# A change to a kernel

A Trainium2 kernel in raw Bass. Each change is traced through the code before it is run; then its result is given, and at the end why.

## The inputs

From the reference program:

~~~python
D_MODEL = 1024
BATCH = 1
SEQ = 256
DEPTH = 2
N_HEADS_A = 8
HEAD_DIM_A = 64
D_A = N_HEADS_A * HEAD_DIM_A
ATTN_PATTERNS = ((128, 1), (512, 4), (2048, 16))
ATTN_BLOCK = 128
NUM_BUCKETS = 32
MAX_DISTANCE = 2048
N_HEADS_M = 4
HEAD_DIM_M = 128
D_M = N_HEADS_M * HEAD_DIM_M
CONV_K = 4
MLSTM_CHUNK = 128
P_IN = 3 * D_A + 2 * D_M
D_FF = 2816
N_EXPERTS = 8
TOP_K = 2
D_FF_E = 3584
N_DENSE = (DEPTH + 1) // 2
N_MOE = DEPTH // 2
ALPHA = (2.0 * DEPTH) ** 0.25
BETA = (8.0 * DEPTH) ** -0.25
LN_EPS = 1e-5
CONV_CH = D_MODEL // 4
CONV_WIDTH = 31
MOBA_HEADS = 4
MOBA_HEAD_DIM = D_MODEL // 16
MOBA_WIDTH = MOBA_HEADS * MOBA_HEAD_DIM
MOBA_BLOCK = 256
MOBA_TOPK = 3
MOBA_Q_CHUNK = 64
GLA_HEADS = 4
GLA_WIDTH = D_MODEL // 2
GLA_DV = GLA_WIDTH // GLA_HEADS
GLA_DK = GLA_DV // 2
GLA_GATE_RANK = 16
GLA_TAU = 16.0
GLA_CHUNK = 32
MIX_WIDTH = CONV_CH + MOBA_WIDTH + GLA_WIDTH
FFN_CONV_WIDTH = 3
NORM_EPS = 1e-6
NEG_INF = -1e30
COL_A = 2 * CONV_CH
COL_B = 3 * MOBA_WIDTH
def setup_inputs(seed=0):
    out = dict(first_inputs(seed))
    for name, value in second_inputs(seed + 1).items():
        if name != "x":
            out[name + "_2"] = value
    return out
def setup_inputs(seed=0):
    import zlib
    import numpy as np
    out = dict(_drawn_inputs(seed))
    spreads = {}
    factors = {'b_gate': 8.0,
     'conv_b': 2.947,
     'm_norm_g': 6.485,
     'router_b': 7.921,
     'conv_b_2': 2.705,
     'conv_ln_b_2': 6.216,
     'gla_gate_b_2': 2.734,
     'ffn_conv_b_2': 3.057}
    for name, (base, spread) in spreads.items():
        noise = np.random.default_rng([zlib.crc32(name.encode()), seed]).standard_normal(out[name].shape)
        drawn = base * np.exp(spread * noise) if base else spread * noise
        out[name] = __import__('jax').numpy.asarray(drawn.astype(out[name].dtype))
    for name, factor in factors.items():
        out[name] = (out[name] * factor).astype(out[name].dtype)
    return out
~~~

## The kernel

This version passes the check below. Parts that the changes do not touch are left out, as marked.

~~~python
from contextlib import ExitStack
import numpy as np
import concourse.bass as bass
from concourse import mybir
ALU = mybir.AluOpType
ACT = mybir.ActivationFunctionType
F32 = mybir.dt.float32
F32R = mybir.dt.float32r
BF16 = mybir.dt.bfloat16
I32 = mybir.dt.int32
AX_X = mybir.AxisListType.X
P = 128
TT = 2
S = TT * P
D = 1024
KC = D // P
HALF = 512
NEG = -1e30
ALPHA = 4.0 ** 0.25
# ... lines 20 to 23 left out
HM, HDM = 4, 128
# ... lines 25 to 28 left out
E_N, D_FF_E = 8, 3584
# ... lines 30 to 33 left out
GCH = 32
# ... lines 35 to 44 left out
MOE_STEPS = D_FF_E // HALF
# ... lines 46 to 50 left out
MOE_UNIT0 = LAYER1_UNITS + MIX1_UNITS
# ... lines 52 to 62 stand in the diff
MERGE_UNITS = tuple((kind, c) for kind, n in (("ga", 4), ("gm", 4), ("a", 2), ("m", 2)) for c in range(n))
# ... lines 64 to 75 left out
OUT2_ROWS = (2, 3, 1, 0)
# ... lines 77 to 83 stand in the diff
BUCKET_W = 384
def constants():
    parts = {}
    def put(name, value):
        parts[name] = np.ascontiguousarray(np.broadcast_to(value, (P, np.shape(value)[-1] if np.ndim(value) else P)),
                                           dtype=np.float32)
# ... lines 90 to 100 left out
    put("causal", np.where(dist >= 0, 0.0, NEG))
    put("glamask", (p // GCH == j // GCH) & (p <= j))
# ... lines 103 to 108 stand in the diff
    exact = BUCKETS // 2
    log_b = exact + (np.log(np.maximum(u, exact).astype(np.float32) / exact) / np.log(2048 / exact)
# ... lines 111 to 116 left out
class Count:
    def __init__(self, const, terms=()):
        self.const, self.terms = const, tuple(terms)
    def __add__(self, n):
        if isinstance(n, Count):
            return Count(self.const + n.const, self.terms + n.terms)
        return Count(self.const + n, self.terms)
    def __mul__(self, n):
        return Count(self.const * n, [(r, k * n) for r, k in self.terms])
    def loop(self, register, step):
        if isinstance(register, int):
            return Count(self.const + register * step, self.terms)
        return Count(self.const, self.terms + ((register, step),))
    def value(self, scale=1, plus=0):
        out = self.const * scale + plus
        for register, k in self.terms:
            out = register * (k * scale) + out
        return out
    def turns(self, ring):
        assert all(k % ring == 0 for _, k in self.terms)
        return Count(self.const // ring, [(r, k // ring) for r, k in self.terms])
# ... lines 138 to 145 left out
def spread(ap, axis, n):
    ap = ap.unsqueeze(axis)
    shape = list(ap.shape)
    shape[axis] = n
    return ap.to_broadcast(shape)
def build(nc, A, out):
    ctx = ExitStack()
    with ctx:
# ... lines 154 to 160 stand in the diff
        w_lo = sb("w_lo", [P, SPL, UW], F32R)
        x = sb("x", [P, TT, D])
# ... lines 163 to 174 left out
        stat = sb("stat", [P, 256])
# ... lines 176 to 181 left out
        K = {}
        def const_tile(name, group, scope=None):
# ... lines 184 to 190 left out
        ident, ones = K["ident"], K["ones"]
        with ExitStack() as b1:
# ... lines 193 to 240 left out
            with ExitStack() as s:
# ... lines 242 to 244 left out
                hT_lo = sb("hT_lo", [P, 2, 2, S], F32R, scope=s)
# ... lines 246 to 263 stand in the diff
            with ExitStack() as s:
# ... lines 265 to 306 left out
        ps = ctx.enter_context(nc.psum_tensor("ps", [P, 8, HALF], F32))
# ... lines 308 to 312 left out
        def bank(b, *shape):
            n = int(np.prod(shape))
            v = ps[:, b:b + -(-n // HALF), :].rearrange("p b n -> p (b n)")[:, 0:n]
            if len(shape) == 2:
                v = v.rearrange("p (a b) -> p a b", a=shape[0])
            if len(shape) == 3:
                v = v.rearrange("p (a b c) -> p a b c", a=shape[0], b=shape[1])
            return v
# ... lines 321 to 323 left out
        def _(sp):
            def load(u, src, width):
                slot = u.const % RAW
                sp.wait_ge(S_.lo_ready, u.value(plus=1))
                dst = raw[:, slot, 0:width].rearrange("p (k n) -> p k n", k=src.shape[1])
                sp.dma_start(dst, src).then_inc(raw_landed[slot], 16)
            def columns(w, c0, n):
                return w.rearrange("(k p) n -> p k n", p=P)[:, :, c0:c0 + n]
            def feed_forward(u, w13, w2, steps):
# ... lines 333 to 341 left out
                pairs = (steps - 1) // 2
# ... lines 343 to 359 left out
            def expert_step(item, e, before, j):
                _, at = moe_step(item, j)
                for i in range(2):
                    load(at + i, expert_up(e, j, 0, i), UW)
                for i in range(2):
# ... lines 365 to 370 stand in the diff
                    for j in range(EARLY, MOE_STEPS):
                        expert_step(item, e, e, j)
# ... lines 373 to 378 stand in the diff
            sp.dma_start(onehot_sb[:], A["onehot"]).then_inc(S_.table_loaded, 16)
            sp.dma_start(relrow[:], A["rel_bias"]).then_inc(S_.table_loaded, 16)
            sp.dma_start(x[:], A["x"][0].rearrange("(t p) d -> p t d", p=P)).then_inc(S_.x_loaded, 16)
            for L in range(2):
                u = Count(0).loop(L, LAYER1_UNITS)
                w_in, w_gate = A["w_in"][L], A["w_gate"][L]
                for n, c in enumerate(IN1_COLS):
# ... lines 386 to 392 left out
                    if (L, n) == (0, 3):
                        sp.dma_start(cst_init[:], A["const3"]).then_inc(S_.start_loaded, 16)
                        sp.dma_start(cst1[:], A["const1"]).then_inc(S_.start_loaded, 16)
# ... lines 396 to 411 left out
            sp.wait_ge(S_.extra_ready, 1)
            extra = sp.value_load(extra_sb[0:1, 0:1], min_val=0, max_val=1)
            with sp.If(extra == 1):
# ... lines 415 to 420 stand in the diff
            for i in range(2):
                load(block2_units(extra) + (i - 2), expert_down(E_N - 1, MOE_STEPS - 1, i), UW)
# ... lines 423 to 430 left out
            for h in range(2):
                sp.wait_ge(S_.result_ready, h + 1)
                sp.dma_start(out[0].rearrange("(t p) d -> p t d", p=P)[:, :, h * HALF:(h + 1) * HALF],
                             xn[:, :, h * HALF:(h + 1) * HALF]).then_inc(S_.result_stored, 16)
            sp.wait_ge(S_.result_stored, 32)
        @block.gpsimd
        def _(pool):
# ... lines 438 to 443 left out
            pool.dma_start(bias_rows.rearrange("(h n) -> h n", h=HA), bvec[:]).then_inc(S_.rows_stored, 16)
            pool.wait_ge(S_.rows_stored, 16)
            for L in range(2):
# ... lines 447 to 464 left out
                    pool.wait_ge(S_.conv1_done, 1)
                pool.dma_start(norm_gb[:, 0, :], over(A["ln_g"][L, 0], D)).then_inc(S_.norm_loaded, 16)
                pool.dma_start(norm_gb[:, 1, :], over(A["ln_b"][L, 0], D)).then_inc(S_.norm_loaded, 16)
                if L == 0:
                    column = lambda dst, v: pool.dma_start(dst, v.rearrange("(c p) -> p c", p=P), allow_slow_non_contiguous=True)                        .then_inc(S_.beta_loaded, 16)
                    for n, v in enumerate((A["ln_b"][0, 0], A["ln_b"][0, 1], A["ln_b"][1, 0])):
                        column(beta(n), v)
                    for l in range(2):
# ... lines 473 to 475 left out
                if L:
                    pool.dma_start(x_rows.rearrange("(t p) d -> p t d", p=P), x[:]).then_inc(S_.rows_stored, 16)
                pool.dma_start(norm_gb[:, 0, :], over(A["ln_g"][L, 1], D)).then_inc(S_.norm_loaded, 16)
                pool.dma_start(norm_gb[:, 1, :], over(A["ln_b"][L, 1], D)).then_inc(S_.norm_loaded, 16)
# ... lines 480 to 483 left out
            extra = pool.value_load(extra_sb[0:1, 0:1], min_val=0, max_val=1)
            with pool.Fori(0, extra * E_N + (E_N - 1)) as e:
                pool.wait_ge(S_.token_ready, Count(0).loop(e, 1).value(plus=1))
# ... lines 487 to 492 stand in the diff
                pool.wait_ge(S_.xn_ready, L * 4 + 12)
# ... lines 494 to 521 left out
            pool.dma_start(norm_gb[:, 0, :], over(A["final_g_2"], D)).then_inc(S_.norm2_loaded, 16)
        @block.tensor
        def _(pe):
# ... lines 525 to 589 left out
            def feed_forward(u, steps, count, hh, hl, sig, xT):
# ... lines 591 to 615 left out
                pairs = (steps - 1) // 2
# ... lines 617 to 659 left out
            def mixer1(L, u):
# ... lines 661 to 703 left out
                def scores(tile, h, b, col):
                    rows = slice(64 * (h % 2), 64 * (h % 2) + 64)
# ... lines 706 to 843 left out
            def router():
                for k in range(KC):
                    if k % 2 == 0:
                        pe.wait_ge(S_.xT_lo_ready, 12 + (9 + k // 2))
# ... lines 848 to 859 stand in the diff
                for t in range(TT):
                    m = pe.matmul(ps[:, 7, 0:8], ones, chosen[:, t], start=t == 0, stop=t == TT - 1)
                m.then_inc(S_.slots_psum, 1)
            def experts():
# ... lines 864 to 871 left out
                def token_sums(item):
                    pe.wait_ge(S_.pick_ready, item.value(plus=1))
                    for t in range(TT):
                        m = pe.matmul(ps[:, 0, 0:1], pick[:, t, :], K["token"][:, t:t + 1], start=t == 0, stop=t == TT - 1)
                    m.then_inc(S_.token_psum, 1)
# ... lines 877 to 882 left out
                def up(at, b, tokens=None):
                    for i in range(2):
                        w = unit_parts(at + i, 4, HALF)
                        if tokens is not None:
                            pe.wait_ge(S_.xg_lo_ready, tokens.value(2, 1 + i))
# ... lines 888 to 896 left out
                def down_half(w, i, h, first, last, buf=0):
                    hT = [v[:, buf].rearrange("p c n -> p (c n)") for v in (hT_hi, hT_lo)]
                    for c in range(2):
                        m = product(ps[:, 4 + h, :], [v[:, (2 * i + c) * P:(2 * i + c + 1) * P] for v in hT],
                                    [v[:, c, h * HALF:(h + 1) * HALF] for v in w], first and (i, c) == (0, 0), last and (i, c) == (1, 1))
                    return m
# ... lines 903 to 911 left out
                def last_down(at, n):
                    pe.wait_ge(S_.heT_lo_ready, n.value(plus=1))
                    w = [unit_parts(at, 2, D)]
# ... lines 915 to 921 stand in the diff
                    pe.wait_ge(S_.silue_ready, n.value(plus=1))
                    up(at, 6, item if j == 0 else None)
                    hidden_T(n + -1)
                    up(at + 2, 2)
# ... lines 926 to 987 stand in the diff
# ... lines 988 to 1014 left out
                def within_chunks():
                    pe.wait_ge(S_.qkg_ready, L + 1)
# ... lines 1017 to 1029 stand in the diff
                    for n in range(NCH - 1):
                        rows = slice(GCH * (n % 4), GCH * (n % 4) + GCH)
                        for c in range(2):
                            for half in range(2):
# ... lines 1034 to 1040 stand in the diff
                        rows = slice(64 * (h % 2), 64 * (h % 2) + 64)
                        m = pe.matmul(ps[:, banks[h % 2], (h // 2) * n:(h // 2) * n + n], qbT[rows, h // 2, tile * P:(tile + 1) * P],
                                      kbT[rows, h // 2, 0:n], start=True, stop=True)
                    m.then_inc(S_.scores2, 1)
                def gla_out(heads):
                    for h in heads:
                        rows = slice(64 * (h % 2), 64 * (h % 2) + 64)
# ... lines 1048 to 1146 left out
            extra = pe.value_load(extra_sb[0:1, 0:1], min_val=0, max_val=1)
# ... lines 1148 to 1152 left out
        def _(act):
# ... lines 1154 to 1158 left out
            def used(u):
                act.wait_ge(S_.unit_used, u.value(plus=SPL + 1))
# ... lines 1161 to 1199 left out
            def feed_forward(u, steps, count, hh, sig, gated, lead):
                def step(j, at, odd, dyn, first=False, led=False):
                    if not first:
                        if not led:
                            split(at + 1)
                        split(at + 2)
                    gated(at, odd, dyn, [at + (2 if first else 3)] + ([at + 3] if first and lead else []))
                    act.wait_ge(sig["h_ready"], dyn.value(plus=3))
                    act.activation(hh[:, odd], sig["h"][:, odd].rearrange("p (c n) -> p c n", c=2), ACT.Copy)\
                       .then_inc(sig["h_hi_ready"], 1)
                step(0, u, 0, count, True)
                pairs = (steps - 1) // 2
# ... lines 1212 to 1235 left out
            def mixer1(L, u):
# ... lines 1237 to 1309 left out
                def pT_pair(pair):
                    for h in (2 * pair, 2 * pair + 1):
# ... lines 1312 to 1314 left out
                        act.activation(pT1[:, h % 2], bank(3 + h % 2, 3, P), ACT.Copy).then_inc(S_.pT1_ready, 1)
# ... lines 1316 to 1345 left out
                for b in range(4):
                    act.wait_ge(S_.merged_ready, L * 4 + b + 1)
                    act.activation(xT_hi[:, 2 * b:2 * b + 2, :], ga[:, 2 * b:2 * b + 2, :], ACT.Copy).then_inc(S_.xT_hi_ready, 1)
# ... lines 1349 to 1354 left out
                x_parts(L * 8 + 4, 0, beta(2 * L))
# ... lines 1356 to 1364 stand in the diff
                        act.wait_ge(S_.xg_psum, item.value(2, b + 1))
                        act.activation(xg_hi[:, 4 * b:4 * b + 4, :], bank(b, 4, P), ACT.Copy).then_inc(S_.xg_hi_ready, 1)
# ... lines 1367 to 1369 left out
                def hidden_part(n, buf=0):
                    act.wait_ge(S_.heT_psum, n.value(plus=1))
# ... lines 1372 to 1378 stand in the diff
                    split(at + 2)
                    if j == 1 and follows:
                        expert_out(at + -1)
                    split(at + 3)
                    split(at + 4)
# ... lines 1384 to 1398 stand in the diff
                split(Count(MOE_UNIT0 + 4))
                for j in range(1, EARLY):
                    step(Count(0), j, False)
                act.wait_ge(S_.extra_ready, 1)
                extra = act.value_load(extra_sb[0:1, 0:1], min_val=0, max_val=1)
# ... lines 1404 to 1410 left out
                for j in range(EARLY, MOE_STEPS):
                    step(item, j, leads=False)
                n, at = moe_step(item + 1, 0)
                hidden_part(n + -1, 1)
                split(at + 1)
# ... lines 1416 to 1425 stand in the diff
                x_parts(L * 8 + 16, 4, scale=gain(2 * L))
# ... lines 1427 to 1438 left out
                act.activation(cols2[:], ps[:, 7, 0:252], ACT.Copy).then_inc(S_.p2_cols_ready, 1)
                act.wait_ge(S_.g16_psum, L + 1)
                act.activation(gT[:], ps[0:16, 6, 0:S], ACT.Copy).then_inc(S_.g16_ready, 1)
# ... lines 1442 to 1459 left out
                act.activation(cumT[:], cumT[:], ACT.Exp, scale=1.0 / TAU).then_inc(S_.gexp_ready, 1)
# ... lines 1461 to 1467 stand in the diff
                m.then_inc(S_.kd_ready, 1)
# ... lines 1469 to 1482 left out
                def pT_pair(pair):
                    for h in (2 * pair, 2 * pair + 1):
# ... lines 1485 to 1487 left out
                        act.activation(pT2[:, h % 2], bank(2 + h % 2, 3, P), ACT.Copy).then_inc(S_.pT2_ready, 1)
# ... lines 1489 to 1512 left out
                act.activation(yA_hi[:, 0:2, :], cvT[:], ACT.Copy).then_inc(S_.yT2_hi_ready, 1)
# ... lines 1514 to 1518 left out
            act.activation(stat[:, 0:1], ones[:, 0:1], ACT.Copy).then_inc(S_.hi_ready, RAW)
            act.wait_ge(S_.bvec_psum, 1)
            act.activation(bvec[:], ps[0:HA, 0, 0:BUCKET_W], ACT.Copy).then_inc(S_.bvec_ready, 1)
# ... lines 1522 to 1530 left out
            extra = act.value_load(extra_sb[0:1, 0:1], min_val=0, max_val=1)
# ... lines 1532 to 1540 left out
        def _(dve):
# ... lines 1542 to 1545 left out
            def used(u):
                dve.wait_ge(S_.unit_used, u.value(plus=SPL + 1))
# ... lines 1548 to 1575 left out
            def col(a, n=1):
                return stat[:, a:a + n]
# ... lines 1578 to 1648 left out
            def feed_forward(u, steps, count, hh, hl, sig, hidden, lead):
                def step(at, odd, dyn, first=False, led=False):
                    if not first:
                        if not led:
                            split(at + 1)
                        split(at + 2)
                    hidden(at, odd, dyn, [at + (2 if first else 3)] + ([at + 3] if first and lead else []))
                    dve.wait_ge(sig["h_hi_ready"], dyn.value(plus=1))
                    dve.tensor_tensor(hl[:, odd], sig["h"][:, odd].rearrange("p (c n) -> p c n", c=2),
                                      hh[:, odd].bitcast(F32), ALU.subtract).then_inc(sig["h_lo_ready"], 1)
                step(u, 0, count, True)
                pairs = (steps - 1) // 2
# ... lines 1661 to 1687 left out
            def mixer1(L, u):
# ... lines 1689 to 1748 left out
                dve.scalar_tensor_tensor(wt0[:, :, 0:P], mu[:, :, 0:P], -1.0, spread(K["future"], 1, HM), ALU.mult, ALU.add)
                dve.scalar_tensor_tensor(wt1[:], mu[:, :, P:S], -1.0, spread(K["future"], 1, HM), ALU.mult, ALU.add)\
# ... lines 1751 to 1776 left out
                pairs = [(t, h) for t in range(TT) for h in range(HM)]
# ... lines 1778 to 1816 left out
                for m_, (kind, c) in enumerate(MERGE_UNITS):
# ... lines 1818 to 1834 left out
                    if kind == "m":
                        for half in range(2):
# ... lines 1837 to 1844 left out
                            dve.tensor_tensor(ga[:, q, :], ga[:, q, :], gm[:, q, :], ALU.add).then_inc(S_.merged_ready, 1)
# ... lines 1846 to 1867 left out
            def router():
# ... lines 1869 to 1872 left out
                pairs = [cmp2[:, i].rearrange("p t (e j) -> p t e j", e=E_N) for i in range(2)]
                dve.tensor_tensor(pairs[0], other, own, ALU.is_gt)
                dve.tensor_tensor(pairs[1], other, own, ALU.is_equal)
# ... lines 1876 to 1888 stand in the diff
                dve.tensor_tensor(rt[:, 3], rt[:, 1], bank(5, TT, E_N), ALU.mult)
# ... lines 1890 to 1893 left out
                    m = dve.tensor_scalar(pick[:, t, :], K["iota"], slot_of[:, t, 0:1], None, ALU.is_equal)
# ... lines 1895 to 1898 left out
                dve.tensor_scalar(extra_sb[:], stat[0:1, 102:103], float(P), 1.0, ALU.is_gt, ALU.mult).then_inc(S_.extra_ready, 1)
                dve.tensor_scalar(slot_of[:, :, E_N:2 * E_N], slot_of[:, :, 0:E_N], float(P), None, ALU.subtract)
                dve.memset(slot_of[:, :, 2 * E_N:], -1.0)
                dve.memset(gate_of[:, :, 2 * E_N:], 0.0)
# ... lines 1903 to 1909 stand in the diff
                dve.drain()
                dve.reciprocal(col(100, 2), col(100, 2))
                dve.drain()
                dve.tensor_tensor(rt[:, 0], rt[:, 0], spread(col(100, 2), 2, E_N), ALU.mult)
# ... lines 1914 to 1921 stand in the diff
                    for t in range(TT):
                        m = dve.tensor_scalar(pick[:, t, :], K["iota"], slot_of[:, t, bass.ds(at, 1)], None, ALU.is_equal)
                    m.then_inc(S_.pick_ready, 1)
                def tokens(item):
                    for b in range(2):
                        dve.wait_ge(S_.xg_hi_ready, item.value(2, b + 1))
                        dve.tensor_tensor(xg_lo[:, 4 * b:4 * b + 4, :], bank(b, 4, P), xg_hi[:, 4 * b:4 * b + 4, :].bitcast(F32),
                                          ALU.subtract).then_inc(S_.xg_lo_ready, 1)
# ... lines 1930 to 1932 left out
                def hidden_part(n, buf=0):
# ... lines 1934 to 1948 stand in the diff
                        split(at + 1)
                    if j == MOE_STEPS - 1 and leads:
# ... lines 1951 to 1974 stand in the diff
                    split(Count(MOE_UNIT0 + n))
                dve.wait_ge(S_.silue_ready, 2)
# ... lines 1977 to 1982 stand in the diff
                    for j in range(EARLY, MOE_STEPS):
                        step(item, j)
# ... lines 1985 to 1987 left out
                for j in range(EARLY, MOE_STEPS):
                    step(item, j, leads=False)
                n, at = moe_step(item + 1, 0)
                hidden_part(n + -1, 1)
# ... lines 1992 to 2002 stand in the diff
                    half_stats(t, h)
            def mixer2(L, u):
# ... lines 2005 to 2047 left out
                dve.tensor_tensor(w16_lo[:], w16[:], w16_hi[:].bitcast(F32), ALU.subtract).then_inc(S_.w16_split, 1)
# ... lines 2049 to 2080 left out
                dve.drain()
# ... lines 2082 to 2088 stand in the diff
                ahead(5)
# ... lines 2090 to 2096 stand in the diff
                        if n == 0:
                            m = dve.tensor_copy(st8[:, 1, c, :], step)
# ... lines 2099 to 2123 left out
                dve.scalar_tensor_tensor(col(96, 8), var, RMS_EPS, col(104, 8), ALU.add, ALU.add).then_inc(S_.sqrt2_in, 1)
# ... lines 2125 to 2143 left out
                dve.tensor_tensor(cvT[:], cvT[:], conv_part[:], ALU.add).then_inc(S_.conv_ready, 1)
# ... lines 2145 to 2234 left out
            extra = dve.value_load(extra_sb[0:1, 0:1], min_val=0, max_val=1)
# ... lines 2236 to 2261 left out
    A = {name: nc.dram_tensor(f"in_{name}", a.shape, mybir.dt.from_np(a.dtype), kind="ExternalInput").ap()
         for name, a in arrays.items()}
# ... lines 2264 to 2267 left out
~~~

## The check

Each version is built for the chip and then run in the instruction-level simulator with its race detector on. The run must end, and the outputs must be finite and agree with the reference within bounds. A version can fail by a data race, a semaphore race, a deadlock, NaN or inf, wrong values, a read of memory that it has not written, or a refusal by the build. The simulator fills memory that was never written with NaN and refuses most reads of bytes that still belong to an earlier tile. The race detector takes semaphore waits and drains, with what follows from them, as order. Queue order serves between TensorE's matmuls and transposes, except in the row-tile case below; on another engine it does not order a compute instruction's write after an earlier compute instruction's read, whatever the distance. It also counts as data races, when nothing orders them, two engines on one PSUM bank and 32-partition quadrant, reads included; two matmuls from different row tiles of one tiling mode into one bank and quadrant; and two Pool instructions in which different Q7 cores both read or both write the same 16 partitions, the cores being counted from each operand's start partition. A wait on an engine's compute instruction covers its earlier compute instructions. Most reads of SBUF or PSUM bytes last written under another tensor's name are refused, padding included.

## Change 1, to the kernel above

~~~diff
--- before.py
+++ after.py
@@ -52,11 +52,9 @@
 BLOCK2_UNIT0 = 2 * MIX1_UNITS + STEP * DENSE_STEPS + E_N * EXPERT_UNITS
 assert LAYER1_UNITS % RAW == 0 and LAYER2_UNITS % RAW == 0 and EXPERT_UNITS % RAW == 0
 EARLY = 5
-PUT_STEP, DISPATCH_STEP = 4, 5
-SCATTERED = {1: (0,), 2: (1, 2), 3: (3,)}
+STORE_STEP, PICK_STEP = 2, 5
 QUARTERS = ((0, 0), (0, 1), (1, 0), (1, 1))
 NORM_ORDER = ((0, 0), (1, 0), (0, 1), (1, 1))
-QUARTER_BANKS = (0, 1, 3, 0)
 def moe_step(item, j):
     n = item * MOE_STEPS + j
     return n, n * EXPERT_STEP + (MOE_UNIT0 - 2)
@@ -77,7 +75,7 @@
 OUT2_BANKS = (1, 2, 5, 6)
 GATE_COL = 2304
 CONST = {"ident": P, "ones": P}
-CONST1 = {"before": P, "future": P, "iota": P, "lower": E_N * E_N, "token": TT}
+CONST1 = {"before": P, "future": P, "iota": P, "lower": E_N * E_N, "token": TT, "outrow": 2 * E_N}
 CONST2 = {"glamask": P, "reset": S, "causal": S}
 CONST_INIT = {"winmask": S, "flip": P}
 GROUPS = (CONST, CONST1, CONST2, CONST_INIT)
@@ -103,6 +101,7 @@
     put("reset", np.broadcast_to((np.arange(S) % GCH != 0), (P, S)))
     put("iota", np.broadcast_to(j, (P, P)))
     put("token", p + P * np.arange(TT)[None, :])
+    put("outrow", S + P * np.arange(2 * E_N))
     e = np.arange(E_N)
     put("lower", np.broadcast_to((e[None, :] < e[:, None]).reshape(1, -1), (P, E_N * E_N)))
     u = np.maximum(S - 1 - np.arange(BUCKET_W), 0)
@@ -154,7 +153,8 @@
         def sb(name, shape, dt=F32, scope=None):
             return (scope or ctx).enter_context(nc.sbuf_tensor(name, shape, dt))
         S_ = Signals(nc, ctx)
-        x_rows = nc.dram_tensor("x_rows", (S, D), F32, kind="Internal").ap()
+        rows = nc.dram_tensor("rows", (S + 2 * E_N * P, D), F32, kind="Internal").ap()
+        x_rows, out_rows = rows[0:S], rows[S:].rearrange("(i p) d -> i p d", p=P)
         bias_rows = nc.dram_tensor("bias_rows", (HA * BUCKET_W,), F32, kind="Internal").ap()
         raw = sb("raw", [P, RAW, UW])
         w_hi = sb("w_hi", [P, SPL, UW], F32R)
@@ -246,18 +246,21 @@
                 slot_of = sb("slot_of", [P, TT, 2 * E_N + 1], scope=s)
                 gate_of = sb("gate_of", [P, TT, 2 * E_N + 1], scope=s)
                 pick = sb("pick", [P, TT, P], scope=s)
-                put = sb("put", [P, TT, P], F32R, scope=s)
+                put = sb("put", [P, TT, P], scope=s)
                 xg_hi = sb("xg_hi", [P, KC, P], F32R, scope=s)
                 xg_lo = sb("xg_lo", [P, KC, P], F32R, scope=s)
-                eo_hi = sb("eo_hi", [P, D], F32R, scope=s)
-                eo_lo = sb("eo_lo", [P, D], F32R, scope=s)
+                eo = sb("eo", [P, D], scope=s)
+                er = sb("er", [P, D], scope=s)
                 y_sum = sb("y_sum", [P, TT, D], scope=s)
                 xr = sb("xr", [P, D], scope=s)
                 token_of = sb("token_of", [P, 1], I32, scope=s)
+                share = sb("share", [P, 2, TT], scope=s)
+                which = sb("which", [P, 2, TT], I32, scope=s)
                 lg8 = sb("lg8", [E_N, S], scope=s)
                 lg = sb("lg", [P, TT, E_N], scope=s)
                 cmp2 = sb("cmp2", [P, 2, TT, E_N * E_N], scope=s)
                 rt = sb("rt", [P, 6, TT, E_N], scope=s)
+                valid, vals, same = [cmp2[:, 0, :, 2 * E_N * i:2 * E_N * (i + 1)] for i in range(3)]
         with ExitStack() as b2:
             cst2 = const_tile("cst2", CONST2, b2)
             cols2 = sb("cols2", [P, 252], scope=b2)
@@ -365,6 +368,9 @@
                     load(at + (2 + i), expert_up(e, j, 1, i), UW)
                 for i in range(2):
                     load(at + (4 + i), expert_down(before, (j - 1) % MOE_STEPS, i), UW)
+            def store_out(item, rows_of):
+                sp.wait_ge(S_.eo_ready, item.value(plus=2))
+                sp.dma_start(rows_of, eo[:]).then_inc(S_.eo_stored, 16)
             def expert_pass(item0):
                 with sp.Fori(0, E_N - 1) as e:
                     item = Count(item0).loop(e, 1)
@@ -373,6 +379,8 @@
                     expert_step(item + 1, e + 1, e, 0)
                     for j in range(1, EARLY):
                         expert_step(item + 1, e + 1, e + 1, j)
+                        if j == STORE_STEP:
+                            store_out(item, out_rows[item0:item0 + E_N][e])
                 for j in range(EARLY, MOE_STEPS):
                     expert_step(Count(item0 + E_N - 1), E_N - 1, E_N - 1, j)
             sp.dma_start(cst[:], A["const0"]).then_inc(S_.ident_loaded, 16)
@@ -415,6 +423,8 @@
                 expert_step(Count(E_N), 0, E_N - 1, 0)
                 for j in range(1, EARLY):
                     expert_step(Count(E_N), 0, 0, j)
+                    if j == STORE_STEP:
+                        store_out(Count(E_N - 1), out_rows[E_N - 1])
                 expert_pass(E_N)
             with sp.Else():
                 sp.nop()
@@ -487,6 +497,27 @@
                 pool.sem_inc(S_.gather_begun, 1)
                 pool.wait_ge(S_.rows_stored, 32)
                 pool.indirect_dma_start(xr[:], None, x_rows, bass.IndirectOffsetOnAxis(token_of[:], 0)).then_inc(S_.rows_gathered, 16)
+            pool.tensor_scalar(y_sum[:], x[:], ALPHA, None, ALU.mult)
+            pool.wait_ge(S_.eo_stored, Count(E_N - 1).loop(extra, E_N).value(16))
+            pool.sem_inc(S_.gather_begun, 1)
+            pool.wait_ge(S_.which_ready, 1)
+            pairs = [(t, i) for t in range(TT) for i in range(2)]
+            into = [(xr, er)[i] for _, i in pairs]
+            def gather(q):
+                t, i = pairs[q]
+                pool.indirect_dma_start(into[q][:], None, rows, bass.IndirectOffsetOnAxis(which[:, i, t:t + 1], 0))\
+                    .then_inc(S_.outs_gathered, 16)
+            gather(0)
+            gather(1)
+            for q, (t, i) in enumerate(pairs):
+                pool.wait_ge(S_.outs_gathered, 16 * (q + 1))
+                pool.tensor_scalar(into[q][:], into[q][:], share[:, i, t:t + 1], None, ALU.mult)
+                pool.drain()
+                m = pool.tensor_tensor(y_sum[:, t, :], y_sum[:, t, :], into[q][:], ALU.add)
+                pool.drain()
+                if q < 2:
+                    gather(q + 2)
+            m.then_inc(S_.y_ready, 1)
             pool.wait_ge(S_.xn_ready, 10)
             pool.dma_start(cst2[:], A["const2"]).then_inc(S_.norm2_loaded, 16)
             for L in range(2):
@@ -848,12 +879,12 @@
                     m = product(ps[0:E_N, 4, 0:S], [v[:, k, :] for v in (rw_hi, rw_lo)], [v[:, k, :] for v in (xT_hi, xT_lo)],
                                 k == 0, k == KC - 1)
                 m.then_inc(S_.logits_psum, 1)
-                pe.wait_ge(S_.lg8_ready, 1)
+                pe.wait_ge(S_.router_acted, 1)
                 for t in range(TT):
                     m = pe.transpose(ps[:, 6, E_N * t:E_N * (t + 1)], lg8[:, t * P:(t + 1) * P], ident[0:E_N, 0:E_N])
                 m.then_inc(S_.logits_psum, 1)
                 busy_while_norm(3, 24)
-                pe.wait_ge(S_.chosen_ready, 1)
+                pe.wait_ge(S_.ranked, 2)
                 chosen = rt[:, 1]
                 pe.matmul(ps[:, 5, 0:16], K["before"], chosen.rearrange("p t e -> p (t e)"), start=True, stop=False)
                 pe.matmul(ps[:, 5, 8:16], ones, chosen[:, 0], start=False, stop=True).then_inc(S_.slots_psum, 1)
@@ -915,7 +946,7 @@
                     down_half(w[0], 0, 0, False, True, 1)
                     down_half(w[0], 0, 1, False, True, 1).then_inc(S_.unit_used, 1)
                     w.append(unit_parts(at + 1, 2, D))
-                    down_half(w[1], 1, 0, False, True, 1).then_inc(S_.eo_psum, 1)
+                    down_half(w[1], 1, 0, False, True, 1).then_inc(S_.last_psum, 1)
                     down_half(w[1], 1, 1, False, True, 1).then_inc(S_.unit_used, 1)
                 def step(item, j, ends=False, leads=False):
                     n, at = moe_step(item, j)
@@ -926,62 +957,47 @@
                     if leads:
                         rows_T(item + 1)
                     if j == 1:
-                        pe.wait_ge(S_.eo_lo_ready, item.value(plus=1))
+                        pe.wait_ge(S_.eo_ready, item.value(plus=1))
                     down(at + 4, n + -1, first=j == 1, last=j == 0, between=(lambda: hidden_T(n)) if ends else None)
                 def put_T(item):
-                    pe.wait_ge(S_.put_ready, item.value(plus=1))
                     for t in range(TT):
                         m = pe.transpose(ps[:, 3, t * P:(t + 1) * P], pick[:, t, :], ident)
-                    m.then_inc(S_.put_psum, 1)
+                    m.then_inc(S_.last_psum, 1)
                 def scatter(quarter, b):
                     t, h = quarter
-                    pe.matmul(ps[:, b, :], put[:, t, :], eo_hi[:, h * HALF:(h + 1) * HALF], start=True, stop=False)
-                    pe.matmul(ps[:, b, :], put[:, t, :], eo_lo[:, h * HALF:(h + 1) * HALF], start=False, stop=True)\
+                    pe.matmul(ps[:, b, :], put[:, t, :], eo[:, h * HALF:(h + 1) * HALF], start=True, stop=True)\
                       .then_inc(S_.y_psum, 1)
-                def early(item):
-                    for j in range(1, EARLY):
-                        step(item + 1, j)
-                        for q in SCATTERED.get(j, ()):
-                            if q == 0:
-                                pe.wait_ge(S_.put_ready, item.value(plus=2))
-                                pe.wait_ge(S_.eo_lo_ready, item.value(plus=2))
-                                pe.wait_ge(S_.y_added, item.value(4, 1))
-                            if q == 3:
-                                pe.wait_ge(S_.y_added, item.value(4, 2))
-                            scatter(QUARTERS[q], QUARTER_BANKS[q])
-                        if j == PUT_STEP:
-                            put_T(item + 1)
                 def late(item, last):
                     for j in range(EARLY, MOE_STEPS):
                         ends = j == MOE_STEPS - 1
                         step(item, j, last and ends, ends and not last)
-                        if j == DISPATCH_STEP and not last:
-                            pe.wait_ge(S_.y_added, item.value(4, 1))
-                            token_sums(item + 1)
+                        if j == PICK_STEP:
+                            if last:
+                                put_T(item)
+                            else:
+                                token_sums(item + 1)
                 dispatch(Count(0))
                 pe.wait_ge(S_.silue_ready, 1)
                 up(Count(MOE_UNIT0), 6, Count(0))
                 up(Count(MOE_UNIT0 + 2), 2)
                 for j in range(1, EARLY):
                     step(Count(0), j)
-                    if j == PUT_STEP:
-                        put_T(Count(0))
                 pe.wait_ge(S_.extra_ready, 1)
                 extra = pe.value_load(extra_sb[0:1, 0:1], min_val=0, max_val=1)
                 with pe.Fori(0, extra * E_N + (E_N - 1)) as e:
                     item = Count(0).loop(e, 1)
                     late(item, False)
-                    step(item + 1, 0)
-                    early(item)
+                    for j in range(EARLY):
+                        step(item + 1, j)
                 item = Count(E_N - 1).loop(extra, E_N)
                 late(item, True)
                 n, at = moe_step(item + 1, 0)
                 last_down(at, n + -1)
-                pe.wait_ge(S_.put_ready, item.value(plus=2))
-                pe.wait_ge(S_.y_added, item.value(4, 1))
+                pe.wait_ge(S_.last_ready, 1)
                 for q in range(4):
                     if q % 2 == 0:
-                        pe.wait_ge(S_.eo_lo_ready, item.value(plus=2 + q // 2))
+                        pe.wait_ge(S_.last_ready, 2 + q // 2)
+                        pe.wait_ge(S_.last_lo_ready, 1 + q // 2)
                     scatter(NORM_ORDER[q], q)
             def mixer2(L, u):
                 busy_while_norm(6, 10 if L else 120)
@@ -1017,13 +1033,13 @@
                     for t in range(TT):
                         for c in range(2):
                             m = pe.transpose(ps[:, 2, (2 * t + c) * P:(2 * t + c + 1) * P], kdT[:, c, t * P:(t + 1) * P], ident)
-                    m.then_inc(S_.kd_psum, 1)
+                    m.then_inc(S_.memory2_psum, 1)
                     for h in range(GH):
                         rows = slice(64 * (h % 2), 64 * (h % 2) + 64)
                         for t in range(TT):
                             m = pe.matmul(bank(3 + h % 2, 2, TT, P)[:, h // 2, t, :], kgT[rows, h // 2, t * P:(t + 1) * P],
                                           qgT[rows, h // 2, t * P:(t + 1) * P], start=True, stop=True)
-                    m.then_inc(S_.at_psum, 1)
+                    m.then_inc(S_.memory2_psum, 1)
                 def state_steps():
                     pe.wait_ge(S_.kd_ready, L + 1)
                     pe.wait_ge(S_.at_ready, L + 1)
@@ -1034,7 +1050,7 @@
                                 h = 2 * c + half
                                 m = pe.matmul(bank(4 + n % 4, 2, 2, GDV)[:, n // 4, c, :], kdz[rows, 2 * (n // 4) + c, half, :],
                                               vc[rows, n // 4, h * GDV:(h + 1) * GDV], start=half == 0, stop=half == 1)
-                    m.then_inc(S_.ds_psum, 1)
+                    m.then_inc(S_.memory2_psum, 1)
                 def scores(tile, banks):
                     n = P * (tile + 1)
                     for h in range(HB):
@@ -1356,9 +1372,9 @@
             def router():
                 split(Count(MOE_UNIT0 + 2))
                 act.wait_ge(S_.logits_psum, 1)
-                act.activation(lg8[:], ps[0:E_N, 4, 0:S], ACT.Copy).then_inc(S_.lg8_ready, 1)
-                act.wait_ge(S_.rexp_in, 1)
-                act.activation(rt[:, 0], rt[:, 0], ACT.Exp).then_inc(S_.rexp_out, 1)
+                act.activation(lg8[:], ps[0:E_N, 4, 0:S], ACT.Copy).then_inc(S_.router_acted, 1)
+                act.wait_ge(S_.ranked, 1)
+                act.activation(rt[:, 0], rt[:, 0], ACT.Exp).then_inc(S_.router_acted, 1)
             def experts():
                 def tokens(item):
                     for b in range(2):
@@ -1372,7 +1388,7 @@
                     act.activation(hT_hi[:, buf], ps[:, 7, :].rearrange("p (c n) -> p c n", c=2), ACT.Copy).then_inc(S_.heT_hi_ready, 1)
                 def expert_out(last_unit):
                     used(last_unit)
-                    act.activation(eo_hi[:], bank(4, D), ACT.Copy).then_inc(S_.eo_hi_ready, 1)
+                    act.activation(eo[:], bank(4, D), ACT.Copy).then_inc(S_.eo_ready, 1)
                 def step(item, j, follows=True, leads=True):
                     n, at = moe_step(item, j)
                     split(at + 1)
@@ -1384,15 +1400,18 @@
                     hidden_part(n + -1)
                     silu(at)
                     split(at + 5)
-                    if j == PUT_STEP + 1:
-                        act.wait_ge(S_.put_psum, item.value(plus=1))
-                        act.activation(put[:], bank(3, TT, P), ACT.Copy).then_inc(S_.put_ready, 1)
-                    if j == MOE_STEPS - 1 and leads:
-                        used(at + 3)
-                        tokens(item + 1)
+                    if j == EARLY - 1 and follows:
+                        act.wait_ge(S_.eo_stored, item.value(16))
+                    if j == MOE_STEPS - 1:
+                        if leads:
+                            used(at + 3)
+                            tokens(item + 1)
+                        else:
+                            act.wait_ge(S_.last_psum, 1)
+                            act.activation(put[:], bank(3, TT, P), ACT.Copy).then_inc(S_.last_ready, 1)
                     split(at + 6)
                 act.activation(stat[:, 5:6], ones[:, 0:1], ACT.Copy).then_inc(S_.silue_ready, 1)
-                act.activation(stat[:, 7:8], ones[:, 0:1], ACT.Copy).then_inc(S_.put_ready, 1)
+                act.activation(stat[:, 7:8], ones[:, 0:1], ACT.Copy).then_inc(S_.eo_ready, 1)
                 tokens(Count(0))
                 split(Count(MOE_UNIT0 + 3))
                 silu(Count(MOE_UNIT0))
@@ -1416,10 +1435,11 @@
                 split(at + 2)
                 for h in range(2):
                     if h == 0:
-                        act.wait_ge(S_.eo_psum, 1)
+                        act.wait_ge(S_.last_psum, 2)
                     else:
                         used(at + 1)
-                    act.activation(eo_hi[:, h * HALF:(h + 1) * HALF], ps[:, 4 + h, :], ACT.Copy).then_inc(S_.eo_hi_ready, 1)
+                    q = slice(h * HALF, h * HALF + 256)
+                    act.activation(eo[:, q], ps[:, 4 + h, 0:256], ACT.Copy).then_inc(S_.last_ready, 1)
                 split(at + 3)
             def mixer2(L, u):
                 square_roots(8 * L, QUARTERS if L else NORM_ORDER)
@@ -1461,7 +1481,7 @@
                 ahead(5)
                 out(5, vc[:, :, 256:512], bank(1, TT, 256))
                 act.wait_ge(S_.zeroed2, L + 1)
-                act.wait_ge(S_.kd_psum, L + 1)
+                act.wait_ge(S_.memory2_psum, L * 3 + 1)
                 for half in range(2):
                     cols = slice(64 * half, 64 * half + 64)
                     m = act.activation(kdz[:, :, half, cols], bank(2, 4, P)[:, :, cols], ACT.Copy)
@@ -1876,13 +1896,13 @@
                 dve.reduce_max(col(100, 2), lg[:], AX_X)
                 dve.drain()
                 dve.tensor_tensor(cmp2[:, 1], cmp2[:, 1], spread(K["lower"], 1, TT), ALU.mult)
-                dve.tensor_tensor(rt[:, 0], lg[:], spread(col(100, 2), 2, E_N), ALU.subtract).then_inc(S_.rexp_in, 1)
+                dve.tensor_tensor(rt[:, 0], lg[:], spread(col(100, 2), 2, E_N), ALU.subtract).then_inc(S_.ranked, 1)
                 dve.drain()
                 dve.tensor_tensor(cmp2[:, 0], cmp2[:, 0], cmp2[:, 1], ALU.add)
                 dve.drain()
                 dve.reduce_sum(rt[:, 2], pairs[0], AX_X)
                 dve.drain()
-                dve.tensor_scalar(rt[:, 1], rt[:, 2], 2.0, None, ALU.is_lt).then_inc(S_.chosen_ready, 1)
+                dve.tensor_scalar(rt[:, 1], rt[:, 2], 2.0, None, ALU.is_lt).then_inc(S_.ranked, 1)
                 dve.drain()
                 dve.tensor_scalar(rt[:, 4], rt[:, 1], 4.0 * S, -4.0 * S, ALU.mult, ALU.add)
                 dve.wait_ge(S_.slots_psum, 1)
@@ -1903,7 +1923,7 @@
                 dve.drain()
                 split(Count(MOE_UNIT0 + 2))
             def gates():
-                dve.wait_ge(S_.rexp_out, 1)
+                dve.wait_ge(S_.router_acted, 2)
                 dve.tensor_tensor(rt[:, 0], rt[:, 0], rt[:, 1], ALU.mult)
                 dve.drain()
                 dve.reduce_sum(col(100, 2), rt[:, 0], AX_X)
@@ -1914,8 +1934,36 @@
                 dve.drain()
                 for b in range(2):
                     dve.tensor_copy(gate_of[:, :, b * E_N:(b + 1) * E_N], rt[:, 0])
-                dve.tensor_scalar(y_sum[:], x[:], ALPHA, None, ALU.mult).then_inc(S_.y_added, 1)
-                dve.drain()
+                dve.drain()
+            def places():
+                slots = slot_of[:, :, 0:2 * E_N]
+                dve.tensor_scalar(valid, slots, 0.0, None, ALU.is_ge)
+                dve.tensor_scalar(same, slots, float(P), None, ALU.is_lt)
+                dve.tensor_scalar(col(103), col(102), float(P), None, ALU.is_gt)
+                dve.drain()
+                dve.tensor_tensor(valid, valid, same, ALU.mult)
+                dve.tensor_tensor(vals, slots, spread(K["outrow"], 1, TT), ALU.add)
+                dve.drain()
+                dve.memset(valid[:, :, 2 * E_N - 1:], 0.0)
+                dve.tensor_scalar(valid[:, :, E_N - 1:E_N], valid[:, :, E_N - 1:E_N], col(103), None, ALU.mult)
+                dve.drain()
+                dve.tensor_tensor(vals, vals, valid, ALU.mult)
+                dve.tensor_tensor(valid, valid, gate_of[:, :, 0:2 * E_N], ALU.mult)
+                dve.drain()
+                dve.reduce_max(col(104, 2), vals, AX_X)
+                dve.reduce_sum(col(106, 2), vals, AX_X)
+                dve.drain()
+                dve.tensor_tensor(col(106, 2), col(106, 2), col(104, 2), ALU.subtract)
+                dve.drain()
+                for i in range(2):
+                    dve.tensor_tensor(same, vals, spread(col(104 + 2 * i, 2), 2, 2 * E_N), ALU.is_equal)
+                    dve.tensor_copy(which[:, i, :], col(104 + 2 * i, 2))
+                    dve.drain()
+                    dve.tensor_tensor(same, same, valid, ALU.mult)
+                    dve.drain()
+                    m = dve.reduce_sum(share[:, i, :], same, AX_X)
+                    dve.drain()
+                m.then_inc(S_.which_ready, 1)
             def experts():
                 def tokens_of(item):
                     at = item.value()
@@ -1934,15 +1982,6 @@
                     dve.wait_ge(S_.heT_hi_ready, n.value(plus=1))
                     dve.tensor_tensor(hT_lo[:, buf], ps[:, 7, :].rearrange("p (c n) -> p c n", c=2), hT_hi[:, buf].bitcast(F32),
                                       ALU.subtract).then_inc(S_.heT_lo_ready, 1)
-                def expert_out(item):
-                    dve.wait_ge(S_.eo_hi_ready, item.value(plus=1))
-                    dve.tensor_tensor(eo_lo[:], bank(4, D), eo_hi[:].bitcast(F32), ALU.subtract).then_inc(S_.eo_lo_ready, 1)
-                def add(item, q):
-                    dve.wait_ge(S_.y_psum, item.value(4, q + 1))
-                    t, h = QUARTERS[q]
-                    y = y_sum[:, t, h * HALF:(h + 1) * HALF]
-                    dve.scalar_tensor_tensor(y, ps[:, QUARTER_BANKS[q], :], gate_of[:, t, bass.ds(item.value(), 1)], y,
-                                             ALU.mult, ALU.add).then_inc(S_.y_added, 1)
                 def step(item, j, follows=True, leads=True):
                     n, at = moe_step(item, j)
                     if j != 1 or follows:
@@ -1951,24 +1990,17 @@
                         dve.wait_ge(S_.token_psum, item.value(plus=1))
                         dve.tensor_copy(token_of[:], ps[:, 0, 0:1]).then_inc(S_.token_ready, 1)
                     split(at + 2)
-                    if j == 1 and follows:
-                        expert_out(item + -1)
                     split(at + 3)
                     split(at + 4)
                     hidden_part(n + -1)
                     split(at + 5)
-                    if follows:
-                        for q in SCATTERED.get(j - 1, ()):
-                            add(item + -1, q)
                     dve.wait_ge(S_.silue_ready, n.value(plus=2))
                     hidden(at)
-                    if j == PUT_STEP + 1 and leads:
-                        dve.wait_ge(S_.put_psum, item.value(plus=1))
+                    if j == PICK_STEP and leads:
                         tokens_of(item + 1)
                     if j == MOE_STEPS - 1 and leads:
                         tokens(item + 1)
                     split(at + 6)
-                dve.memset(stat[:, 6:7], 0.0).then_inc(S_.eo_lo_ready, 1)
                 tokens(Count(0))
                 gates()
                 for n in range(3, 6):
@@ -1977,6 +2009,8 @@
                 hidden(Count(MOE_UNIT0))
                 for j in range(1, EARLY):
                     step(Count(0), j, False)
+                    if j == 1:
+                        places()
                 extra = dve.value_load(extra_sb[0:1, 0:1], min_val=0, max_val=1)
                 with dve.Fori(0, extra * E_N + (E_N - 1)) as e:
                     item = Count(0).loop(e, 1)
@@ -1992,11 +2026,15 @@
                 split(at + 1)
                 split(at + 2)
                 for h in range(2):
-                    dve.wait_ge(S_.eo_hi_ready, item.value(plus=1 + h))
-                    q = slice(h * HALF, (h + 1) * HALF)
-                    dve.tensor_tensor(eo_lo[:, q], ps[:, 4 + h, :], eo_hi[:, q].bitcast(F32), ALU.subtract).then_inc(S_.eo_lo_ready, 1)
+                    if h == 0:
+                        dve.wait_ge(S_.last_psum, 2)
+                    else:
+                        used(at + 1)
+                    q = slice(h * HALF + 256, (h + 1) * HALF)
+                    dve.tensor_copy(eo[:, q], ps[:, 4 + h, 256:]).then_inc(S_.last_lo_ready, 1)
+                dve.wait_ge(S_.y_ready, 1)
                 for q, (t, h) in enumerate(NORM_ORDER):
-                    dve.wait_ge(S_.y_psum, item.value(4, q + 1))
+                    dve.wait_ge(S_.y_psum, q + 1)
                     dve.scalar_tensor_tensor(quarter(t, h), ps[:, q, :], gate_of[:, t, bass.ds(item.value(), 1)],
                                              y_sum[:, t, h * HALF:(h + 1) * HALF], ALU.mult, ALU.add)
                     dve.drain()
@@ -2082,7 +2120,7 @@
                 for j in range(4):
                     dve.tensor_copy(qgm[:].rearrange("p c t j n -> p (c t) j n")[:, :, j, GCH * j:GCH * (j + 1)],
                                     qcT[:].rearrange("p c (t n) -> p (c t) n", t=TT)[:, :, GCH * j:GCH * (j + 1)])
-                dve.wait_ge(S_.at_psum, L + 1)
+                dve.wait_ge(S_.memory2_psum, L * 3 + 2)
                 for q in range(2):
                     m = dve.tensor_tensor(atT[:, q::2], bank(3 + q, 2, TT, P), spread(spread(K["glamask"], 1, TT), 1, 2), ALU.mult)
                 m.then_inc(S_.at_ready, 1)
@@ -2090,7 +2128,7 @@
                 convolve(2)
                 ahead(6)
                 convolve(1)
-                dve.wait_ge(S_.ds_psum, L + 1)
+                dve.wait_ge(S_.memory2_psum, L * 3 + 3)
                 for n in range(NCH - 1):
                     for c in range(2):
                         step = bank(4 + n % 4, 2, 2, GDV)[:, n // 4, c, :]
~~~

### Trace

1. Hunks in order.
   - Constants: STORE_STEP=2 and PICK_STEP=5 replace the scatter tables.
   - CONST1 gains `outrow` (16 columns, values 256+128i).
   - DRAM `rows` is (256+2048) x 1024, split into `x_rows` and `out_rows`.
   - SBUF: `put` becomes F32. `eo_hi`/`eo_lo` become `eo`/`er`. `share` and `which` are new. `valid`, `vals`, `same` are views of `cmp2[:, 0]`.
   - SP: `store_out` on `eo_ready` and `eo_stored`.
   - Pool: fills `y_sum`, gathers four times, scales and adds, then increments `y_ready`.
   - TensorE: `router_acted`, `ranked`, `last_psum`, `last_ready`, `last_lo_ready`. Scatters remain only for the last item.
   - mixer2: three semaphores become `memory2_psum` (values 3L+1 to 3L+3).
   - ScalarE: `eo` copy, `eo_stored` wait, `put` copy, and a last evacuation of columns 0:256 of banks 4 and 5.
   - VectorE: `places()`, the adds removed, and a last evacuation of columns 256:512 of banks 4 and 5.

2. Space and shapes. `eo_hi`+`eo_lo` were 8192 bytes per partition, and `eo`+`er` are 8192. `share` and `which` are 16 bytes each and `outrow` is 64 bytes, so growth is small. `cmp2[:, 0]` is [P,2,64] and the three views use columns 0:16, 16:32 and 32:48, so they fit. `which` is I32 written by `tensor_copy` from fp32 integers up to 2303, which are exact.

3. Do the row numbers and gates agree? For item i a slot s in [0,128) gives row 256+128i+s, matching `out_rows[i]` row s. Index 15 is zeroed, and index 7 is kept only when `col(102) > 128`. That matches `extra`: items 0..6 are stored without it and 0..14 with it. A token with one stored expert gets max=row and sum-max=0. It then gathers row 0 of `x_rows`, already written behind `rows_stored` 32, with share 0, because `valid` is 0 wherever `vals` is 0. The values are right. The line that fills column 102 on all partitions is left out.

4. Can the store chain deadlock or overwrite? ScalarE's initial copy makes `eo_ready` 1. `expert_out` for item 0 runs at item 1, j=1 and makes it 2. PE waits `item.value(plus=1)`=2 there, and SP's `store_out(0)` waits 2. At item 1, j=4 ScalarE waits `eo_stored` >= 16, which SP issued after its j=2 loads. Item 6 makes `eo_ready` 8, and SP waits 8. At item 7, j=4 the wait is 112 = 7 stores. Pool waits `Count(7)` x 16 = 112. With `extra`, item 7 is stored at the SP `If` and the total is 240. The full increments are awaited before reuse, and each next store follows an ScalarE `eo_ready` increment that came after the previous wait, so no partial count mixes.

5. Pool sums. The write of `y_sum` is followed by waits, the in-place scale and `pool.drain()` before the first add. Each add is drained before `gather(q+2)` refills its buffer. `gather(0)` and `gather(1)` share `outs_gathered`. The wait for 16 at q=0 can be met by some completions of each gather: the Trainium skill (DMA: Bandwidth & Descriptors) says that two DMAs in flight on one semaphore let a partial count pass before the first has landed. The buffer `xr` could then be scaled while its bytes are still arriving. That is a possible race in its own right. No printed line waits on `gather_begun`.

6. Router semaphores. `ranked` reaches 1 after `rt[:,0]` and 2 after `rt[:,1]`, both from VectorE. `router_acted` reaches 1 after `lg8` and 2 after the exponential. Waits of 1 and 2 fit. The `memory2_psum` order is kd, at, ds, all on TensorE: 1, 2, 3 for L=0 and 4, 5, 6 for L=1, matching the waits. These renamings hold.

7. `places()` hazards, line by line. Most groups end in a drain, but this one reads:
   `dve.tensor_tensor(vals, vals, valid, ALU.mult)`
   `dve.tensor_tensor(valid, valid, gate_of[:, :, 0:2 * E_N], ALU.mult)`
   `dve.drain()`
   Is the second one's write of `valid` ordered behind the first one's read? No drain, wait or semaphore stands between them. By the check's terms, VectorE queue order does not order a write after an earlier read. This write after a read on `cmp2[:, 0, :, 0:16]` is unordered, and it occurs on every run at item 0, j=1.

8. Last evacuation, h=0. ScalarE: `act.wait_ge(S_.last_psum, 2)`, then it reads `ps[:, 4, 0:256]`. VectorE: `dve.wait_ge(S_.last_psum, 2)`, then it reads `ps[:, 4, 256:]`. `last_psum` is 1 after `put_T` and 2 after `down_half(w[1], 1, 0, ...)`. Both reads are released by the same increment. Do other waits separate them? ScalarE does no wait on `last_lo_ready`, and VectorE none on `last_ready`. The removed lines had VectorE wait on `eo_hi_ready`, which put its read after ScalarE's; that order has gone.

9. Columns 0:256 and 256:512 of fp32 are bytes 0:1024 and 1024:2048 of one 2 KiB bank. Both reads cover all 128 partitions, so all four quadrants. The Trainium skill (PSUM) states that ScalarE-read with VectorE-read on one bank and quadrant collides even on disjoint columns. For h=1 both engines use `used(at + 1)` before bank 5, so the same pair recurs. The check counts these as data races.

10. Final scatter. Banks 0 to 3 are written after `last_ready` 1, then `last_ready` 2 or 3 with `last_lo_ready` 1 or 2, so both halves of `eo` and all of `put` are covered. `put` was copied from bank 3 before `last_ready` 1, so the q=3 write there is ordered. VectorE takes `y_psum` q+1 after `y_ready`. Values and order hold here.

11. Weighing: values, counts and space hold. Two unordered pairs stand on every schedule: the `valid` overwrite in `places()`, met first, and the ScalarE/VectorE reads of banks 4 and 5. The shared gather semaphore is a lesser, possible fault. The forecast is a reported data race.

Verdict before the run: it fails with a data race (chance of passing: 4 in 100).

### Result

The version failed with a semaphore race.

~~~text
SemaphoreRace: Pool (I-1553) waits for semaphore $138 outs_gathered >= 16, which can be met by Pool (I-1548) (incremented it to 16) and also by Pool (I-1551) (incremented it to 32): on hardware the wait may pass after either.
~~~

## Trying a fix

Step 5 named it: `gather(0)` (I-1548) and `gather(1)` (I-1551) fly together on `outs_gathered`, $138, so 16 is ambiguous. Each gather needs its predecessor's wait first. Step 7's unordered `valid` overwrite and the bank reads of steps 8 and 9 are to be ordered too.

~~~diff
--- before.py
+++ after.py
@@ -509,13 +509,12 @@
                     .then_inc(S_.outs_gathered, 16)
             gather(0)
-            gather(1)
             for q, (t, i) in enumerate(pairs):
                 pool.wait_ge(S_.outs_gathered, 16 * (q + 1))
+                if q < 3:
+                    gather(q + 1)
                 pool.tensor_scalar(into[q][:], into[q][:], share[:, i, t:t + 1], None, ALU.mult)
                 pool.drain()
                 m = pool.tensor_tensor(y_sum[:, t, :], y_sum[:, t, :], into[q][:], ALU.add)
                 pool.drain()
-                if q < 2:
-                    gather(q + 2)
             m.then_inc(S_.y_ready, 1)
             pool.wait_ge(S_.xn_ready, 10)
@@ -1949,4 +1948,5 @@
                 dve.drain()
                 dve.tensor_tensor(vals, vals, valid, ALU.mult)
+                dve.drain()
                 dve.tensor_tensor(valid, valid, gate_of[:, :, 0:2 * E_N], ALU.mult)
                 dve.drain()
@@ -2027,8 +2027,5 @@
                 split(at + 2)
                 for h in range(2):
-                    if h == 0:
-                        dve.wait_ge(S_.last_psum, 2)
-                    else:
-                        used(at + 1)
+                    dve.wait_ge(S_.last_ready, 2 + h)
                     q = slice(h * HALF + 256, (h + 1) * HALF)
                     dve.tensor_copy(eo[:, q], ps[:, 4 + h, 256:]).then_inc(S_.last_lo_ready, 1)
~~~

Gather q+1 now follows the wait for gather q, and the buffer it fills was drained one turn earlier. The new drain orders the `valid` write. VectorE waits for `last_ready` 2 and 3, each raised after ScalarE's read of that bank, so no cycle arises. No semaphore is added and space is unchanged. The risk is a further fault in left-out lines, such as a waiter on `gather_begun`; passing is more likely than not. Chance of passing: 70 in 100.

The patched version passed the check.

The run confirms that the patched version passes, though it was not run on a chip. Waiting before the next gather cures the reported race. No run tested the `valid` drain or the `last_ready` waits alone. Two gathers no longer overlap, nor do the engines' reads of one bank; a semaphore per buffer, or a bank per engine, would keep overlap. "the buffer it fills was drained one turn earlier" fails for `gather(1)`: `er` was still unused. "Each gather needs its predecessor's wait first" holds only while the gathers share one semaphore and each wait counts one gather more than the last.

## Why change 1 failed

The deciding rule is the check's: for two DMAs on one semaphore, an increment that a wait does not count is safe only if it is ordered after the wait, or after the increments that the wait counted. The second gather was ordered after neither. The Trainium skill (DMA: Bandwidth & Descriptors) gives the ground on the chip: the engines of a DMA finish independently, so a count can mix two DMAs. Before the change these four gathers did not exist; the printed gather loop issues one per turn on `rows_gathered`, behind a wait on `token_ready`.

The result could be wrong on a chip too: Pool could scale `xr` in place while some of its rows are still arriving, and those rows would enter `y_sum` stale or unscaled.

The trace in hindsight. Step 5 found the shared semaphore and quoted the right skill rule, then called it "a possible race in its own right". Step 11 ranked it "a lesser, possible fault". The check lists a semaphore race as a failure in itself, and two gathers issued before the first wait make it certain, whatever the timing. The forecast of a reported data race therefore named the wrong kind of failure.

Step 7 is unproved as a certain failure. The printed rule objects to the `valid` lines, but the failing run did not report them, and the patched version has a drain there, so no run shows that the drain was needed.

Steps 8 and 9 named another fault, which the check's rule on two engines in one PSUM bank and quadrant supports. The failing run reported only the semaphore race, and the patched version orders the two reads, so the runs neither confirm nor refute it.

To carry over. When a change puts two DMAs in flight on one semaphore, check what each wait counts. A wait for the full count of both is safe. A wait that counts only the first needs the second ordered after that wait, or after the increments that it counted; otherwise the second needs its own semaphore. Without one of these the wait is a semaphore race for this check, and a hazard on the chip as well.
